# A change to a kernel

A Trainium2 kernel in raw Bass. Each change is traced through the code before it is run; then its result is given, and at the end why.

## The inputs

From the reference program:

~~~python
D_MODEL = 2048
BATCH = 1
SEQ = 128
DEPTH = 1
DEC_BATCH = 1
DEC_SEQ = 128
PAST_LEN = 128
GRID_W = 64
GLA_W = D_MODEL // 2
CONV_W = D_MODEL - GLA_W
GLA_HEADS = 4
DV_HEAD = GLA_W // GLA_HEADS
DK_HEAD = DV_HEAD // 2
GLA_DK = GLA_HEADS * DK_HEAD
GATE_RANK = 16
GATE_TAU = 16.0
CHUNK = 64
CONV_K = 31
N_EXPERTS = 16
N_GROUPS = 4
EXPERTS_PER_GROUP = N_EXPERTS // N_GROUPS
TOP_K = 2
MOE_FF = D_MODEL // 2
EXPERT_BLOCK = 128
DEEPNORM_ALPHA = (2 * DEPTH) ** 0.25
DEEPNORM_BETA = (8 * DEPTH) ** -0.25
EPS = 1e-5
V_START = 2 * GLA_DK
V_END = V_START + GLA_W
SPLIT_POINTS = (GLA_DK, 2 * GLA_DK, V_END, V_END + GLA_W, V_END + GLA_W + GATE_RANK, V_END + GLA_W + 2 * GATE_RANK)
IN_COLS = SPLIT_POINTS[-1] + 2 * CONV_W
kernel_name = 'hybrid_gla_conformer_moe_diffusion_step'
~~~

The reference program's inputs, by name, type and shape:

~~~text
x_prompt: float32 [1, 128, 2048]
x_sample: float32 [1, 128, 2048]
state_gla: float32 [1, 1, 2, 4, 128, 256]
c: float32 [1, 2048]
c_ctx: float32 [2048]
w_mod: float32 [1, 2048, 12288]
b_mod: float32 [1, 12288]
w_in: float32 [1, 2048, 5152]
w_gate_up: float32 [1, 2, 16, 512]
b_gate: float32 [1, 2, 512]
gla_norm_g: float32 [1, 1024]
w_dw: float32 [1, 31, 1024]
b_dw: float32 [1, 1024]
conv_ln_g: float32 [1, 1024]
conv_ln_b: float32 [1, 1024]
w_out: float32 [1, 2048, 2048]
ln1_g: float32 [1, 2048]
ln1_b: float32 [1, 2048]
ln2_g: float32 [1, 2048]
ln2_b: float32 [1, 2048]
w_router: float32 [2048, 16]
b_router: float32 [16]
w_e_gate: float32 [1, 16, 2048, 1024]
w_e_up: float32 [1, 16, 2048, 1024]
w_e_down: float32 [1, 16, 1024, 2048]
~~~

## The kernel

This version passes the check below. Parts that the changes do not touch are left out, as marked.

~~~python
from contextlib import ExitStack
import concourse.bass as bass
from concourse import mybir
ALU = mybir.AluOpType
ACT = mybir.ActivationFunctionType
F32 = mybir.dt.float32
I32 = mybir.dt.int32
U32 = mybir.dt.uint32
AX = mybir.AxisListType
P = 128
G = 2
D = 2048
KT = D // P
BANK = 512
NQ = D // BANK
HEADS, DK, DV = 4, 128, 256
# ... lines 17 to 30 left out
SLOTS = 8
DEEP = 12
UNIT = 2048
SEG_UNITS = KT
PASS_UNITS = 8
PASSES_IN = 5
PASS_COL = (4128, 3104, 0, 1024, 2048)
# ... lines 38 to 47 stand in the diff
C_SUM = C_SEL + 8 * P
# ... lines 49 to 53 left out
def hybrid_step(nc, x_prompt, x_sample, state_gla, c, c_ctx, w_mod, b_mod, w_in, w_gate_up, b_gate,
# ... lines 55 to 57 left out
    with ExitStack() as ctx:
# ... lines 59 to 61 left out
        def sem(name):
            return ctx.enter_context(nc.semaphore(name))
        ps = [ctx.enter_context(nc.psum_tensor(f"bank{i}", [P, BANK], F32)) for i in range(8)]
        ring = sb("ring", [P, SLOTS, UNIT])
        xres = sb("xres", [P, G, D])
        hT = sb("hT", [P, KT, G * P])
        arena = sb("arena", [P, 5 * 2048])
        work = sb("work", [P, 10720])
# ... lines 70 to 78 left out
        rt = sb("rt", [P, 14, 32])
        extra = sb("extra", [P, 4, NE * MAX_EXTRA])
        steps = sb("steps", [P, 5, NSTEP + 1], I32)
        def part(t, at, *dims):
            n = 1
            for d in dims:
                n *= d
            v = t[:, at:at + n]
            if len(dims) == 2:
                return v.rearrange("p (a b) -> p a b", a=dims[0])
            if len(dims) == 3:
                return v.rearrange("p (a b c) -> p a b c", a=dims[0], b=dims[1])
            return v
        modrow = part(late, 0, 4, BANK)
        lnrow = part(late, UNIT, 2, BANK)
        condT = part(late, UNIT + 1024, KT, 32)
# ... lines 95 to 105 left out
        wgu = part(arena, 5120, 2, BANK)
# ... lines 107 to 109 left out
        h2 = part(arena, 0, G, D)
        g2b = part(arena, 4096, G, D)
        g1b = part(arena, 4096, G, D)
        yf = part(arena, 8192, D)
        kTt = part(work, 0, 2, HEADS, P)
        kdec = part(work, 1024, 2, BANK)
        attnT = part(work, 2048, 2, HEADS, P)
        qTt = part(work, 3072, 2, HEADS, P)
        smid = part(work, 4096, 2, HEADS, DV)
        sig = part(work, 4096, G, 1024)
        s0 = part(work, 6144, 2, HEADS, DV)
# ... lines 121 to 127 stand in the diff
        XT = part(work, 0, KT, CAP)
        hs = part(work, 2048, 2, BANK)
        hh = part(work, 3072, 2, BANK)
        lng = part(work, 4096, D)
        lnb = part(work, 6144, D)
        junk = part(work, 8192, BANK)
        hT8 = part(work, 8192, FT, P)
        hTs = part(work, 8192, 4, 2 * ONE)
        places = part(work, 9216, 4 * P)
        place3 = part(work, 10560, P)
        hTs3 = part(work, 8704, 4, 2 * ONE)
# ... lines 139 to 147 left out
        before = const[:, C_BEFORE:C_BEFORE + P]
# ... lines 149 to 158 left out
        slot = [sem(f"slot{i}") for i in range(DEEP)]
        used = sem("weights_used")
        s_zero = sem("zeroed")
        s_const, s_rows, s_tap, s_wz, s_wgu, s_s0, s_wr, s_bmod, s_ln, s_lnb, s_ln2 = [
            sem(n) for n in ("const_in", "rows_in", "taps_in", "wz_in", "wgu_in", "s0_in", "router_in",
                             "bmod_in", "ln1_in", "ln1_bcast_in", "ln2_bcast_in")]
        s_sum = sem("sum_columns_in")
        s_cond, s_ident, cond_ps = [sem(n) for n in ("cond_in", "ident_in", "cond_ps")]
        s_x = [sem("x_prompt_in"), sem("x_sample_in")]
        silu_c = sem("cond_silu")
        rows_ps, tap_ps, cond_rdy, tap_rdy, xpos = [sem(n) for n in (
            "rows_ps", "tap_ps", "cond_ready", "tap_ready", "pos_added")]
        xT_ps, xT_ev, part_ev, col_ps, bcol_rdy, col_rdy, h_dve, h_act = [sem(n) for n in (
# ... lines 172 to 177 stand in the diff
        uT_ps, uT_ev, conv_c, back_ps, back_var, back_sd, back_ev = [sem(n) for n in (
            "uT_ps", "uT_evacuated", "conv_chain", "conv_back_ps", "conv_var", "conv_sd", "conv_normed")]
        a_ps, a_exp, a_rdy, at_ps, at_ev, kv_ps, kv_ev, kv2_ps, o_ps, o_sq, o_rdy = [sem(n) for n in (
            "decays_ps", "decays_exp", "qk_decayed", "attn_ps", "attn_masked", "kv_ps", "state_mid", "kv2_ps",
            "o_ps", "o_rms", "o_ready")]
        fin_rdy, state_out = sem("final_state_ready"), sem("state_out")
        yT_ps, yT_ev, cT_ps, cT_ev = [sem(n) for n in ("yT_ps", "yT_evacuated", "cT_ps", "cT_evacuated")]
        g1_in, mod2_in, row2, g1_row, mod2_row = [sem(n) for n in (
            "g1_broadcast", "ln1_mod_broadcast", "ln1_mod_rows", "g1_rows_kept", "ln1_mod_rows_kept")]
        m_ev, half_out, ln_v, ln_s, xn_rdy, h2_rdy, h2T_ps, h2T_v, h2T_s, lg_ps = [sem(n) for n in (
            "m_evacuated", "out_proj_prompt", "ln1_var", "ln1_sd", "x_normed", "h2_ready", "h2T_ps", "h2T_dve", "h2T_act", "logits_ps")]
        lmax, lexp, sel_rdy, rk_ps, tab_rdy = [sem(n) for n in (
            "logit_max", "logit_exp", "selected", "rank_ps", "steps_ready")]
        dch, ach = sem("dve_chain"), sem("act_chain")
        st_sel, st_gath, st_wTp, st_wN, st_xv, st_cmb, st_add = [sem(n) for n in (
            "step_selected", "step_gather_ps", "step_wT_ps", "step_wT", "step_x", "step_combine_ps", "step_added")]
        bk_a, bk_v, bk_hTp, bk_hT, bk_y = [sem(n) for n in (
            "block_gate", "block_up", "block_hT_ps", "block_hT", "block_y")]
        places_rdy, g2_row, g2_in = [sem(n) for n in ("places_ready", "g2_rows_kept", "g2_broadcast")]
        x1_rdy, added, t_var, t_sd, out_s = [sem(n) for n in (
            "x1_ready", "all_steps_added", "tail_var", "tail_sd", "out_done")]
        t_out = [sem("y_prompt_ready"), sem("y_sample_ready")]
        pch = sem("pool_chain")
        wmod2, win2, wout2 = w_mod[0], w_in[0], w_out[0]
# ... lines 202 to 208 stand in the diff
            eng.wait_ge(tab_rdy, 1)
# ... lines 210 to 222 left out
        block = ctx.enter_context(nc.Block())
# ... lines 224 to 238 stand in the diff
                        unit(ring[:, n % SLOTS, :].rearrange("p (i n) -> p i n", i=4),
                             wmod2[u * 512:(u + 1) * 512, s * D + qb * BANK:s * D + (qb + 1) * BANK]
                             .rearrange("(i p) n -> p i n", i=4))
            def wide_pass(w, col, us=range(PASS_UNITS), seg=None, kt0=0):
                for i, u in enumerate(us):
                    unit(ring[:, n % SLOTS, :].rearrange("p (i n) -> p i n", i=2),
# ... lines 245 to 248 left out
            for qb in range(1, NQ):
# ... lines 250 to 258 left out
            def expert(t, e, first=False):
                for i in range(STEP_UNITS):
                    sl = i % DEEP
                    r = i // 2
                    if i < 16:
                        w = w_e_gate if i % 2 == 0 else w_e_up
                        src = w[0, e, r * 256:(r + 1) * 256, :].rearrange("(i p) n -> p i n", i=2)
                        dst = buffer(sl).rearrange("p (i n) -> p i n", i=2)
                    else:
# ... lines 268 to 280 stand in the diff
            sp.wait_ge(tab_rdy, 2)
            with sp.Fori(0, MAX_EXTRA) as j:
                go = sp.value_load(steps[0:1, 3, bass.ds(j + NE, 1)], min_val=0, max_val=1)
                eo = sp.value_load(steps[0:1, 0, bass.ds(j + NE, 1)], min_val=0, max_val=NE - 1)
                with sp.If(go > 0):
                    expert(j + NE, eo)
        @block.gpsimd
        def _(pool):
            for t in (condT[:, :, :], modrow[:, :, :], lnrow[:, :, :], wgu, attnT, uT):
                nc.gpsimd.memset(t, 0.0).then_inc(s_zero, 1)
            nc.gpsimd.memset(zT, 1.0).then_inc(s_zero, 1)
            def gates(g):
                for d in range(2):
# ... lines 294 to 305 stand in the diff
            pool.wait_ge(tab_rdy, 2)
            for g in range(G):
                nc.gpsimd.tensor_tensor(xres[:, g, :], xres[:, g, :], lng, ALU.mult).then_inc(pch, 1)
            for g in range(G):
                pool.wait_ge(pch, g + 1)
                nc.gpsimd.tensor_tensor(xres[:, g, :], xres[:, g, :], lnb, ALU.add).then_inc(x1_rdy, 1)
# ... lines 312 to 315 left out
        def _(act):
            n = 0
            def link(ins):
                nonlocal n
                n += 1
                ins.then_inc(ach, 1)
                act.wait_ge(ach, n)
# ... lines 323 to 332 left out
            act.dma_start(rows[56:88, :], r128(b_mod[0, 0:2 * D])).then_inc(s_rows, 16)
# ... lines 334 to 337 left out
            for kt in range(KT):
                q, j = divmod(kt, NQ)
                act.wait_ge(col_rdy, q + 1)
                nc.scalar.activation(hT[:, kt, P:2 * P], hT[:, kt, P:2 * P], ACT.Identity,
                                     bias=modcol[:, 0, q, j, 1:2], scale=modcol[:, 1, q, j, 1:2]).then_inc(h_act, 1)
            act.dma_start(wz, win2[:, Z_COL:Z_COL + 32].rearrange("(k p) n -> p k n", p=P)).then_inc(s_wz, 16)
            act.dma_start(const[:, P:C_SEL], table[:, P:C_SEL]).then_inc(s_const, 16)
            act.dma_start(const[:, C_SUM + 2:C_END], table[:, C_SUM + 2:C_END]).then_inc(s_const, 16)
            act.dma_start(taprow[0:TAPS, :], w_dw[0]).then_inc(s_tap, 16)
            act.dma_start(taprow[TAPS:TAPS + 1, :], b_dw).then_inc(s_tap, 16)
            act.wait_ge(s_zero, 7)
            mod_rows = b_mod[0].rearrange("(s q j) -> q s j", q=NQ, j=BANK)
            for g in range(G):
                act.dma_start(modrow[g:97 + g:32, :, :], mod_rows[:, 2:6, :]).then_inc(s_bmod, 16)
            for i, w in enumerate((ln1_g, ln1_b)):
                for g in range(G):
                    act.dma_start(lnrow[g:97 + g:32, i, :], w[0].rearrange("(q j) -> q j", q=NQ)).then_inc(s_ln, 16)
            for d in range(2):
                act.dma_start(wgu[RANK * d:RANK * d + RANK, d, :], w_gate_up[0, d]).then_inc(s_wgu, 16)
            act.dma_start(wgu[2 * RANK:2 * RANK + 1, :, :], b_gate).then_inc(s_wgu, 16)
            def evac(p, dst, func):
                act.wait_ge(used, pass_end(p))
                for g in range(G):
                    for hf in range(2):
                        nc.scalar.activation(dst[:, g, hf * BANK:(hf + 1) * BANK],
# ... lines 363 to 369 left out
            def gates(g, banks):
                if g == 0:
                    act.wait_ge(gate_rdy, 2)
                for d in range(2):
                    dst = gg[:, g, d, :]
                    act.wait_ge(gate_ps, 2 * (1 - g) + d + 1)
                    nc.scalar.activation(grelu[:, d, :], ps[banks[d]][:, :], ACT.Relu, scale=-1.0).then_inc(gate_out, 1)
                    link(nc.scalar.activation(dst, ps[banks[d]][:, :], ACT.Abs))
                    link(nc.scalar.activation(dst, dst, ACT.Exp, scale=-1.0))
# ... lines 379 to 396 stand in the diff
                for g in range(G):
                    act.dma_start(scratch[place, g].rearrange("(q j) -> q j", q=NQ),
                                  modrow[g:97 + g:32, place, :]).then_inc(signal, 16)
# ... lines 400 to 413 stand in the diff
                                         ACT.Exp).then_inc(a_exp, 1)
# ... lines 415 to 467 left out
            for g in range(G):
                for q in range(NQ):
                    act.dma_start(g2q[32 * q:32 * q + 32, g, :],
                                  scratch[3, g, q * BANK:(q + 1) * BANK].partition_broadcast(32)).then_inc(g2_in, 16)
            act.wait_ge(x1_rdy, 2)
            act.dma_start(lng, ln2_g[0].partition_broadcast(P)).then_inc(s_ln2, 16)
            act.dma_start(lnb, ln2_b[0].partition_broadcast(P)).then_inc(s_ln2, 16)
            def up_done(t):
                act.wait_ge(used, t * STEP_UNITS + (PRE_UNITS + 16))
            def down_done(t):
                act.wait_ge(used, t * STEP_UNITS + (PRE_UNITS + 24))
            def one(t):
                up_done(t)
                nc.scalar.copy(hs[:, 0, :], ps[0][:, :]).then_inc(bk_a, 1)
                act.wait_ge(bk_hTp, t * 3 + 1)
# ... lines 483 to 517 left out
        def _(pe):
            n = 0
            mm = nc.tensor.matmul
            tr = nc.tensor.transpose
            def arrive():
                pe.wait_ge(slot[n % SLOTS], 16 * (n // SLOTS + 1))
# ... lines 524 to 526 left out
            def seg_units(bank, kts):
                nonlocal n
                for kt in kts:
                    arrive()
                    for q in range(NQ):
                        last = mm(ps[bank][seg_slice(q), :], condT[:, kt, :],
# ... lines 533 to 538 stand in the diff
                    if qb:
                        pe.wait_ge(part_ev, 2 * qb - 1 + s)
                    elif s:
                        x_transposed(0)
                    for u in range(4):
                        arrive()
                        for i in range(4):
                            last = mm(ps[4 + s][seg_slice(i), :], condT[:, 4 * u + i, :],
                                      ring[:, n % SLOTS, i * BANK:(i + 1) * BANK], start=(u == 0), stop=(u == 3))
                        last.then_inc(used, 1)
                        n += 1
            def x_transposed(g):
# ... lines 551 to 554 left out
                for b in range(4):
                    if g:
                        pe.wait_ge(xT_ev, b + 1)
                    for i in range(4):
                        kt = 4 * b + i
# ... lines 560 to 571 left out
            def wide_pass(bank, us=range(PASS_UNITS), before=None, after=None):
                nonlocal n
                for u in us:
                    arrive()
                    for i in range(2):
                        kt = 2 * u + i
# ... lines 578 to 584 left out
                    last.then_inc(used, 1)
# ... lines 586 to 612 left out
            pe.wait_ge(col_rdy, NQ)
# ... lines 614 to 616 left out
            def gates(g, banks):
                for d in range(2):
                    mm(ps[banks[d]][:, :], zT[:, g * P:(g + 1) * P], wgu[:, d, :], start=True, stop=True).then_inc(gate_ps, 1)
# ... lines 620 to 629 left out
            for p in range(1, PASSES_IN):
                def free_bank(k):
# ... lines 632 to 639 left out
                    if p == 3 and k == 0:
# ... lines 641 to 655 stand in the diff
                        pe.wait_ge(s_wgu, 48)
# ... lines 657 to 664 stand in the diff
                        else:
                            pe.wait_ge(back_ev, 1)
                        for cc in range(CC):
                            last = tr(ps[BACK_BANKS[g][cc // 4]][:, (cc % 4) * P:(cc % 4 + 1) * P], convacc[:, cc, g, :], ident)
# ... lines 669 to 673 left out
            def segment_part(k):
                seg_units(0, range((0, 3, 6, 9, 12)[k], (3, 6, 9, 12, 16)[k]))
            def decays(gi, g):
# ... lines 677 to 683 stand in the diff
                for d in range(2):
                    for h in range(HEADS):
                        last = mm(ps[2 + d][:, h * P:(h + 1) * P], gg[:, g, d, h * P:(h + 1) * P], incl[d],
                                  start=True, stop=True)
                    last.then_inc(a_ps, 1)
                for d in range(2):
                    mm(ps[4 + d][:, :], rest[d], gg[:, g, d, :], start=True, stop=True).then_inc(a_ps, 1)
                for i in range(2):
                    for h in range(HEADS):
                        last = tr(ps[6 + i][:, h * P:(h + 1) * P], qk[:, g, i * 512 + h * P:i * 512 + (h + 1) * P], ident)
                    last.then_inc(a_ps, 1)
# ... lines 695 to 710 left out
            def outputs(gi, g):
# ... lines 712 to 715 left out
                for h in range(HEADS):
# ... lines 717 to 723 left out
                    for i, (d, ch, st) in enumerate(parts):
                        r = slice(HALF * ch, HALF * ch + HALF)
                        last = mm(o[r, :], qTt[:, d, h, r], st[:, d, h, :], start=False,
# ... lines 727 to 729 left out
            def conv_transposed(i):
# ... lines 731 to 733 left out
                for k in range(4):
# ... lines 735 to 742 stand in the diff
            segment_part(1)
# ... lines 744 to 749 left out
            decays(1, 0)
# ... lines 751 to 757 left out
            for i in range(G * 8):
                g, kt = divmod(i, 8)
# ... lines 760 to 764 left out
            def h2_transposed(g):
                pe.wait_ge(h2_rdy, g + 1)
                for b in range(4):
                    if g:
                        pe.wait_ge((h2T_v, h2T_s)[b % 2], b // 2 + 1)
                    for i in range(4):
                        kt = 4 * b + i
# ... lines 772 to 782 left out
            for g in range(G):
                for u in range(PASS_UNITS):
                    at = (n + u) % SLOTS
                    pe.wait_ge(slot[at], 16 * ((n + u) // SLOTS + 1))
                    for i in range(2):
                        kt = 2 * u + i
# ... lines 789 to 794 left out
                    if g == 1:
                        last.then_inc(used, 1)
# ... lines 797 to 814 left out
            def unit_in(t, i):
                sl = i % DEEP
                pe.wait_ge(slot[sl], t * 32 + 16 * ((PRE_UNITS // SLOTS if sl < SLOTS else 0) + i // DEEP + 1))
# ... lines 818 to 824 left out
            def up(t, *parts, rest=False):
                pe.wait_ge(st_xv, t * 4 + 4)
                for i in range(16):
# ... lines 828 to 841 left out
                    for c0, rows, place in parts:
                        for k in range(2):
                            kt = 2 * (i // 2) + k
# ... lines 845 to 849 left out
                    last.then_inc(used, 1)
                pe.wait_ge(st_sel, t + 2)
            def down(t, *parts):
                pe.wait_ge(bk_hT, t * 2 + 2)
                for i in range(FT):
# ... lines 855 to 861 left out
                    last.then_inc(used, 1)
# ... lines 863 to 871 left out
            def one(t):
# ... lines 873 to 877 left out
                for j in range(G * NQ):
# ... lines 879 to 886 left out
                    mm(ps[j][:, :], wselT[r, g, :], yf[r, g * BANK:(g + 1) * BANK], start=True, stop=True).then_inc(st_cmb, 1)
# ... lines 888 to 903 left out
            def three(t):
# ... lines 905 to 917 left out
                for j in range(G * NQ):
# ... lines 919 to 922 left out
                    mm(ps[j][:, :], wselT3[r, g, :], yf[r, 2 * BANK:3 * BANK], start=False, stop=True).then_inc(st_cmb, 1)
            def four(t):
# ... lines 925 to 936 left out
                for j in range(G * NQ):
                    g, q = divmod(j, NQ)
                    mm(ps[j][:, :], wselT[:, g, :], yf[:, q * BANK:(q + 1) * BANK], start=True, stop=True).then_inc(st_cmb, 1)
# ... lines 940 to 947 left out
        def _(dve):
            n = 0
            v = nc.vector
            def link(ins):
                nonlocal n
                n += 1
                ins.then_inc(dch, 1)
                dve.wait_ge(dch, n)
            link(v.memset(small[:, 63:64], EPS))
            dve.wait_ge(s_zero, 1)
# ... lines 958 to 960 left out
            def part_out(qb, s):
                dve.wait_ge(used, (10 * qb - 2 if qb else 0) + 4 * (s + 1))
# ... lines 963 to 967 left out
            def x_out(g):
                if g:
                    dve.wait_ge(s_x[1], 32)
                    v.tensor_tensor(xres[:, 1, :], xres[:, 1, :], posb, ALU.add).then_inc(xpos, 1)
# ... lines 972 to 982 left out
            v.tensor_scalar(bcol[:, 1], ps[6][:, 72:88].rearrange("p (a c) -> p a c", a=NQ),
                            1.0, None, ALU.add).then_inc(bcol_rdy, 1)
            dve.wait_ge(bcol_rdy, 1)
            dve.wait_ge(xT_ev, 8)
            for qb in range(NQ):
# ... lines 988 to 990 left out
                v.tensor_tensor(modcol[:, :, qb], ps[6][:, 0:16].rearrange("p (s j c) -> p s j c", s=2, j=NQ),
                                bcol[:, :, qb].unsqueeze(3).broadcast_to([P, 2, NQ, G]), ALU.add).then_inc(col_rdy, 1)
                dve.wait_ge(col_rdy, qb + 1)
                for j in range(NQ):
# ... lines 995 to 1000 stand in the diff
            dve.wait_ge(xpos, 1)
            for i in range(4):
                g, hf = divmod(i, 2)
# ... lines 1004 to 1009 stand in the diff
                v.tensor_copy(uT[:, 4 * (i % 2):4 * (i % 2) + 4, g, PAD:PAD + P],
                              ps[U_BANKS[i]][:, :].rearrange("p (c t) -> p c t", c=4)).then_inc(uT_ev, 1)
            dve.wait_ge(uT_ev, 4)
            done = 0
            for c0 in range(0, CC, 2):
                for k in range(TAPS):
                    for cc in (c0, c0 + 1):
                        src = uT[:, cc, :, k:k + P]
                        if k == 0:
                            last = v.tensor_scalar(convacc[:, cc], src, tapT[:, cc, 0:1], tapT[:, cc, TAPS:TAPS + 1],
                                                   ALU.mult, ALU.add)
                        else:
                            dve.wait_ge(conv_c, done - 1)
                            last = v.scalar_tensor_tensor(convacc[:, cc], src, tapT[:, cc, k:k + 1], convacc[:, cc],
# ... lines 1024 to 1029 stand in the diff
                    link(v.bn_stats(stats[:, g, b, :], ps[BACK_BANKS[g][b]][:, :]))
                v.bn_aggr(small[:, 50 + 2 * g:52 + 2 * g], stats[:, g, 0:2, :]).then_inc(back_var, 1)
                dve.wait_ge(back_sd, g + 1)
                link(v.reciprocal(small[:, 34 + g:35 + g], small[:, 32 + g:33 + g]))
                for b in range(2):
                    last = v.tensor_scalar(cn[:, g, b * BANK:(b + 1) * BANK], ps[BACK_BANKS[g][b]][:, :],
# ... lines 1036 to 1038 left out
            def gla(gi, g):
                for d in range(2):
# ... lines 1041 to 1048 left out
                    dve.wait_ge(a_ps, 6 * gi + 6)
                    v.tensor_tensor(kTt[:, d], ps[7][:, :].rearrange("p (h t) -> p h t", h=HEADS), kTt[:, d],
# ... lines 1051 to 1056 stand in the diff
                                      ps[2 + d][:, :].rearrange("p (h t) -> p h t", h=HEADS)).then_inc(at_ev, 1)
                if g == 1:
                    dve.wait_ge(s_s0, 16)
                    dve.wait_ge(cT_ps, 4)
                    for i in range(8):
                        d, h = divmod(i, HEADS)
                        dve.wait_ge(kv_ps, i // 2 + 1)
                        v.scalar_tensor_tensor(smid[:, d, h, :], s0[:, d, h, :], decay[:, d, d, h:h + 1],
                                               ps[4 + i // 2][:, (i % 2) * DV:(i % 2 + 1) * DV],
                                               ALU.mult, ALU.add).then_inc(kv_ev, 1)
                else:
                    dve.wait_ge(kv_ev, 12)
                    for i in range(8):
                        d, h = divmod(i, HEADS)
                        dve.wait_ge(kv2_ps, i // 2 + 1)
                        v.scalar_tensor_tensor(s0[:, d, h, :], smid[:, d, h, :], decay[:, d, 1 - d, h:h + 1],
                                               ps[4 + i // 2][:, (i % 2) * DV:(i % 2 + 1) * DV],
                                               ALU.mult, ALU.add).then_inc(fin_rdy, 1)
# ... lines 1075 to 1080 left out
            def segment_in(s, bank, units):
                dve.wait_ge(used, units)
                v.tensor_tensor(modrow[:, s - 2, :], ps[bank][:, :], modrow[:, s - 2, :], ALU.add).then_inc(seg_dve, 1)
            dve.wait_ge(ev[4], 4)
            gla(0, 1)
            dve.wait_ge(s_bmod, 32)
            segment_in(4, 0, pass_end(4) + 1 + SEG_UNITS)
            gla(1, 0)
            for i in range(4):
                g, b = divmod(i, 2)
                dve.wait_ge(yT_ps, i + 1)
                v.tensor_tensor(hT[:, 4 * b:4 * b + 4, g * P:(g + 1) * P],
                                ps[2 + i][:, :].rearrange("p (k t) -> p k t", k=4),
# ... lines 1094 to 1100 stand in the diff
            dve.wait_ge(g1_in, 32)
            def evacuate(p, g):
                nonlocal n
                for hf in range(2):
# ... lines 1105 to 1108 left out
                    dve.wait_ge(m_ev, 4 * p + 2 * g + hf + 1)
# ... lines 1110 to 1123 stand in the diff
                dve.wait_ge(ln_s, g + 1)
# ... lines 1125 to 1129 left out
                v.scalar_tensor_tensor(h2[:, g, :], h2[:, g, :], small[:, 42 + g:43 + g], B2b[:, g, :],
                                       ALU.mult, ALU.add).then_inc(h2_rdy, 1)
# ... lines 1132 to 1144 left out
            v.tensor_scalar(places[:, 3 * P:4 * P], iota, float(CAP), None, ALU.add).then_inc(places_rdy, 1)
# ... lines 1146 to 1209 left out
            v.tensor_scalar(steps[:, 1, 0:NE], rt[:, 10, 0:NE], 1.0, None, ALU.add).then_inc(tab_rdy, 1)
# ... lines 1211 to 1239 left out
            def add(t):
                for j in range(8):
# ... lines 1242 to 1244 left out
                    v.tensor_tensor(xres[:, g, cs], ps[j][:, :], xres[:, g, cs], ALU.add).then_inc(st_add, 1)
            gained = [hs[:, 0, :], hs[:, 1, :], hh[:, 0, :], hh[:, 1, :]]
            def gain_add(t):
                dve.wait_ge(pch, 2 * G)
                dve.wait_ge(g2_in, 16 * (G + G * NQ))
                for j in range(9):
# ... lines 1251 to 1255 left out
                    if j:
                        g, q = divmod(j - 1, 4)
                        cs = slice(q * BANK, (q + 1) * BANK)
                        dve.wait_ge(st_add, t * 8 + (8 + j))
# ... lines 1260 to 1266 stand in the diff
                dve.wait_ge(bk_a, t * 3 + 3)
                v.tensor_tensor(hTs, hs[:, 1, 0:256].rearrange("p (c s) -> p c s", c=4),
# ... lines 1269 to 1275 stand in the diff
                add(t)
            def two(t):
# ... lines 1278 to 1280 left out
                gathered(t + 1, 0)
# ... lines 1282 to 1288 stand in the diff
                e = dve.value_load(steps[0:1, 0, bass.ds(t, 1)], min_val=0, max_val=NE - 1)
                weigh(wsel3, e, place3).then_inc(bk_v, 1)
                dve.wait_ge(st_wTp, t + 1)
                v.tensor_copy(wselT3, ps[4][:, 256:512].rearrange("p (g t) -> p g t", g=G))
                weights_next(t)
                dve.wait_ge(bk_a, t * 3 + 1)
                v.tensor_tensor(hh[:, 0, :], hs[:, 0, :], ps[1][:, :], ALU.mult).then_inc(bk_v, 1)
                dve.wait_ge(used, t * STEP_UNITS + (PRE_UNITS + 16))
                v.tensor_copy(hh[:, 1, :], ps[3][:, :]).then_inc(bk_v, 1)
                gathered(t + 1, 0)
                dve.wait_ge(bk_hTp, t * 3 + 1)
                v.tensor_copy(hT8[:, 0:4, :], ps[0][:, :].rearrange("p (c s) -> p c s", c=4)).then_inc(bk_hT, 1)
                dve.wait_ge(bk_hTp, t * 3 + 3)
                dve.wait_ge(bk_a, t * 3 + 3)
                v.tensor_tensor(hTs3, hs[:, 1, 0:256].rearrange("p (c s) -> p c s", c=4),
                                ps[3][:, 0:256].rearrange("p (c s) -> p c s", c=4), ALU.mult).then_inc(bk_hT, 1)
                gathered(t + 1, 1)
                dve.wait_ge(used, t * STEP_UNITS + (PRE_UNITS + 24))
                v.tensor_copy(yf[:, BANK:2 * BANK], ps[1][:, :]).then_inc(bk_y, 2)
                gain_add(t)
            def four(t):
                weights_next(t)
# ... lines 1311 to 1314 left out
                for hf in range(2):
                    dve.wait_ge(bk_hTp, t * 3 + 2 * hf + 1)
# ... lines 1317 to 1323 stand in the diff
            dve.wait_ge(places_rdy, 1)
            dve.wait_ge(tab_rdy, 1)
# ... lines 1326 to 1332 stand in the diff
            v.memset(small[:, 62:63], 0.0).then_inc(added, 1)
            dve.wait_ge(added, 1)
            for g in range(G):
                for q in range(NQ):
# ... lines 1337 to 1339 left out
            for g in range(G):
                dve.wait_ge(t_sd, g + 1)
                link(v.reciprocal(small[:, 42 + g:43 + g], small[:, 40 + g:41 + g]))
                for hf in range(2):
# ... lines 1344 to 1346 left out
                    v.scalar_tensor_tensor(xres[:, g, cs], xres[:, g, cs], small[:, 42 + g:43 + g], lnb[:, cs],
                                           ALU.mult, ALU.add).then_inc(t_out[g], 1)
# ... lines 1349 to 1381 left out
def kernel(**inputs):
# ... lines 1383 to 1389 left out
    for name, a in [(n, inputs[n]) for n in _INS] + [("table", table), ("pos", pos)]:
        a = _np.ascontiguousarray(a)
        arrays[f"in_{name}_dram"] = a
        args.append(nc.dram_tensor(f"in_{name}_dram", a.shape, _mybir.dt.from_np(a.dtype), kind="ExternalInput").ap())
    for i, (shape, dtype) in enumerate(_OUTS):
        dt = _mybir.dt.from_np(_np.dtype(dtype))
        args.append(nc.dram_tensor(f"out_{i}_dram", shape, dt, kind="ExternalOutput").ap())
# ... lines 1397 to 1399 left out
~~~

## The check

Each version is built for the chip and then run in the instruction-level simulator with its race detector on. The run must end, and the outputs must be finite and agree with the reference within bounds. A version can fail by a data race, a semaphore race, a deadlock, NaN or inf, wrong values, a read of memory that it has not written, or a refusal by the build. The simulator fills memory that was never written with NaN and refuses most reads of bytes that still belong to an earlier tile.

## Change 1, to the kernel above

~~~diff
--- before.py
+++ after.py
@@ -38,10 +38,12 @@
 Z_COL = 3072
 GATE_BANKS = {1: (1, 2), 0: (2, 3)}
 U_BANKS = (5, 6, 0, 5)
-BACK_BANKS = ((6, 0), (1, 6))
+BACK_BANKS = ((6, 0), (1, 0))
+SUM_BANK = 4
 H2T_BANKS = (0, 1, 2, 5)
 STEP_UNITS = 24
 PRE_UNITS = 6 * SEG_UNITS + (PASSES_IN + 2) * PASS_UNITS
+PE_UNITS = PRE_UNITS - SEG_UNITS
 MAX_EXTRA = G * P * 2 // (CAP + 1)
 NSTEP = NE + MAX_EXTRA
 C_ID, C_INCF, C_RESTF, C_INCB, C_RESTB, C_BEFORE, C_ONES, C_IOTA, C_SEL = [P * i for i in range(9)]
@@ -121,7 +123,8 @@
         UW = P + 2 * PAD
         uT = part(work, 8192, CC, G, UW)
         modpart = part(work, 0, 2, BANK)
-        grelu = part(work, 0, 2, BANK)
+        grelu = part(arena, 4096, 2, BANK)
+        segacc = part(work, 0, G, D)
         segrow = part(work, 3072, BANK)
         G2b = part(work, 0, G, D)
         B2b = part(work, 4096, G, D)
@@ -172,6 +175,7 @@
             "xT_ps", "xT_evacuated", "modpart_evacuated", "modcol_ps", "bcol_ready", "modcol_ready",
             "h1_prompt", "h1_sample")]
         seg_out, seg_add, seg_dve = [sem(n) for n in ("seg_out", "seg_added", "seg_evacuated")]
+        g1_acc, g1_ps, g1_add, col_one = [sem(n) for n in ("g1_products", "g1_sum_ps", "g1_added", "one_columns")]
         z_ps, z_ev, gate_ps, gate_out, gate_rdy = [sem(n) for n in (
             "z_ps", "z_evacuated", "gate_ps", "gate_out", "gate_ready")]
         ev = [sem(f"pass{i}_evacuated") for i in range(PASSES_IN)]
@@ -202,7 +206,7 @@
         def pass_bank(p, i):
             return (4 * p + i) % 7
         def pass_end(p):
-            return 2 * SEG_UNITS + PASS_UNITS + 2 * PASS_UNITS * p - (1 if p else 0)
+            return 2 * SEG_UNITS + PASS_UNITS * (1 + p) + max(0, PASS_UNITS * (p - 2) - 1)
         def seg_slice(q):
             return slice(32 * q, 32 * q + 32)
         def for_steps(eng, one, two, three, four):
@@ -224,15 +228,20 @@
         @block.sync
         def _(sp):
             n = 0
-            def unit(dst, src):
+            by_pe, by_dve = [], []
+            def unit(dst, src, dve_unit=False):
                 nonlocal n
                 if n >= SLOTS:
-                    sp.wait_ge(used, n - SLOTS + 1)
+                    if n - SLOTS in by_dve:
+                        sp.wait_ge(g1_acc, G * (by_dve.index(n - SLOTS) + 1))
+                    else:
+                        sp.wait_ge(used, by_pe.index(n - SLOTS) + 1)
+                (by_dve if dve_unit else by_pe).append(n)
                 sp.dma_start(dst, src).then_inc(slot[n % SLOTS], 16)
                 n += 1
             def segment(s, kts=range(KT)):
                 for kt in kts:
-                    unit(ring[:, n % SLOTS, :], wmod2[kt * P:(kt + 1) * P, s * D:(s + 1) * D])
+                    unit(ring[:, n % SLOTS, :], wmod2[kt * P:(kt + 1) * P, s * D:(s + 1) * D], s == 2)
             def first_mod(qb):
                 for s in range(2):
                     for u in range(4):
@@ -268,13 +277,13 @@
                         src = w_e_down[0, e, (i - 16) * P:(i - 15) * P, :]
                         dst = buffer(sl)
                     if first and i < SLOTS:
-                        sp.wait_ge(used, PRE_UNITS + i - SLOTS + 1)
+                        sp.wait_ge(used, PE_UNITS + i - SLOTS + 1)
                     elif first and i == SLOTS:
                         sp.wait_ge(lg_ps, 2)
                     elif first and i == SLOTS + 2:
                         sp.wait_ge(g2_row, 32)
                     elif not first or i >= DEEP:
-                        sp.wait_ge(used, t * STEP_UNITS + (PRE_UNITS + i - DEEP + 1))
+                        sp.wait_ge(used, t * STEP_UNITS + (PE_UNITS + i - DEEP + 1))
                     sp.dma_start(dst, src).then_inc(slot[sl], 16)
             for t in range(NE):
                 expert(t, t % NGRP * PER + t // NGRP, t == 0)
@@ -294,12 +303,13 @@
                     pool.wait_ge(gate_out, 4 * (1 - g) + 2 * d + 2)
                     nc.gpsimd.tensor_tensor(gg[:, g, d, :], gg[:, g, d, :], grelu[:, d, :], ALU.add).then_inc(gate_rdy, 1)
             def add_segment(s):
-                pool.wait_ge(seg_out, s - 1)
+                pool.wait_ge(seg_out, 1)
                 nc.gpsimd.tensor_tensor(modrow[:, s - 2, :], modrow[:, s - 2, :], segrow, ALU.add).then_inc(seg_add, 1)
             gates(1)
             pool.wait_ge(s_bmod, 32)
-            add_segment(2)
             gates(0)
+            pool.wait_ge(g1_ps, 1)
+            nc.gpsimd.memset(attnT, 0.0).then_inc(s_zero, 1)
             add_segment(3)
             pool.wait_ge(xn_rdy, 2)
             pool.wait_ge(s_lnb, 32)
@@ -379,18 +389,16 @@
                     nc.scalar.activation(dst, dst, ACT.Ln, bias=ones[:, 0:1]).then_inc(gate_out, 1)
             def segment_out(s):
                 act.wait_ge(used, pass_end(2 * s - 2) + 1)
-                if s == 3:
-                    act.wait_ge(seg_add, 1)
                 nc.scalar.copy(segrow, ps[7][:, :]).then_inc(seg_out, 1)
             gates(1, GATE_BANKS[1])
             evac(2, qk, ACT.Copy)
-            segment_out(2)
             gates(0, GATE_BANKS[0])
             evac(3, vv, ACT.Copy)
             for g in range(G):
                 act.wait_ge(back_var, g + 1)
                 nc.scalar.activation(small[:, 32 + g:33 + g], small[:, 51 + 2 * g:52 + 2 * g], ACT.Sqrt,
                                      bias=small[:, 63:64]).then_inc(back_sd, 1)
+            act.wait_ge(gate_rdy, 4)
             evac(4, rs, ACT.Silu)
             segment_out(3)
             def keep(place, signal):
@@ -400,14 +408,14 @@
             def broadcast(dst, place, signal):
                 for g in range(G):
                     act.dma_start(dst[:, g, :], scratch[place, g].partition_broadcast(P)).then_inc(signal, 16)
-            act.wait_ge(seg_add, 1)
+            act.wait_ge(g1_add, 1)
             keep(0, g1_row)
             for gi, g in enumerate((1, 0)):
                 if gi:
                     act.wait_ge(o_ps, 2)
                 else:
                     act.wait_ge(gate_rdy, 4)
-                    act.wait_ge(seg_add, 2)
+                    act.wait_ge(seg_add, 1)
                 for d in range(2):
                     act.wait_ge(a_ps, 6 * gi + 1 + d)
                     nc.scalar.activation(qTt[:, d], ps[2 + d][:, :].rearrange("p (h t) -> p h t", h=HEADS),
@@ -533,6 +541,9 @@
                                   ring[:, n % SLOTS, q * BANK:(q + 1) * BANK], start=(kt == 0), stop=(kt == KT - 1))
                     last.then_inc(used, 1)
                     n += 1
+            def skip_unit():
+                nonlocal n
+                n += 1
             def first_mod(qb):
                 nonlocal n
                 for s in range(2):
@@ -641,15 +652,26 @@
                         pe.wait_ge(uT_ev, 4)
                     if p == 4 and k == 0:
                         pe.wait_ge(gate_out, 8)
+                    if p == 4 and k == 2:
+                        pe.wait_ge(g1_add, 1)
                     if k == 3:
                         pe.wait_ge(ev[p - 1], 1)
                 def after(u):
                     s = 2 + (p - 1) // 2
-                    if u == 0 and p == 1:
+                    if u == 0 and p == 3:
                         pe.wait_ge(tap_rdy, 2)
-                    if u == 0 and p == 3:
-                        pe.wait_ge(seg_out, 1)
-                    seg_units(7, [8 * ((p - 1) % 2) + u])
+                    if p >= 3:
+                        seg_units(7, [8 * (p - 3) + u])
+                    else:
+                        skip_unit()
+                    if p == 3 and u == 4:
+                        pe.wait_ge(g1_acc, G * SEG_UNITS)
+                        pe.wait_ge(col_one, 1)
+                        for g in range(G):
+                            for q in range(NQ):
+                                last = mm(ps[SUM_BANK][seg_slice(q), :], rt[:, g, :], segacc[:, g, q * BANK:(q + 1) * BANK],
+                                          start=(g == 0), stop=(g == 1))
+                        last.then_inc(g1_ps, 1)
                     if p == 1 and u == 2:
                         pe.wait_ge(ev[0], 4)
                         pe.wait_ge(z_ev, 1)
@@ -657,8 +679,8 @@
                         gates(1, GATE_BANKS[1])
                     if p == 2 and u == 1:
                         u_transposed()
-                    if p == 4 and u in (1, 4):
-                        g = (u - 1) // 3
+                    if p == 4 and u in (4, 7):
+                        g = (u - 4) // 3
                         if g == 0:
                             pe.wait_ge(ev[3], 4)
                             pe.wait_ge(conv_c, TAPS * CC)
@@ -677,7 +699,7 @@
                 if gi == 0:
                     pe.wait_ge(gate_rdy, 4)
                     pe.wait_ge(ev[4], 4)
-                    pe.wait_ge(seg_out, 2)
+                    pe.wait_ge(seg_out, 1)
                 else:
                     pe.wait_ge(o_rdy, 4)
                     pe.wait_ge(kv_ev, 8)
@@ -735,8 +757,8 @@
                     cc = 4 * (i % 2) + k
                     last = tr(ps[1][:, k * P:(k + 1) * P], cn[:, g, cc * P:(cc + 1) * P], ident)
                 last.then_inc(cT_ps, 1)
+            decays(0, 1)
             pe.wait_ge(back_ev, 2)
-            decays(0, 1)
             conv_transposed(0)
             segment_part(0)
             conv_transposed(1)
@@ -995,6 +1017,26 @@
                     kt = NQ * qb + j
                     v.tensor_scalar(hT[:, kt, 0:P], hT[:, kt, 0:P], modcol[:, 1, qb, j, 0:1], modcol[:, 0, qb, j, 0:1],
                                     ALU.mult, ALU.add).then_inc(h_dve, 1)
+            link(v.memset(rt[:, 0:2, :], 0.0))
+            link(v.memset(rt[:, 0, 0:1], 1.0))
+            v.memset(rt[:, 1, 1:2], 1.0).then_inc(col_one, 1)
+            made = 0
+            def seg_product(kt):
+                nonlocal made
+                unit = 2 * SEG_UNITS + PASS_UNITS + 2 * kt + 1
+                dve.wait_ge(slot[unit % SLOTS], 16 * (unit // SLOTS + 1))
+                w = ring[:, unit % SLOTS, :]
+                for g in range(G):
+                    if kt == 0:
+                        last = v.tensor_scalar(segacc[:, g, :], w, condT[:, kt, g:g + 1], None, ALU.mult)
+                    else:
+                        dve.wait_ge(g1_acc, made - 1)
+                        last = v.scalar_tensor_tensor(segacc[:, g, :], w, condT[:, kt, g:g + 1], segacc[:, g, :],
+                                                      ALU.mult, ALU.add)
+                    last.then_inc(g1_acc, 1)
+                    made += 1
+            for kt in range(8):
+                seg_product(kt)
             dve.wait_ge(tap_ps, 1)
             v.tensor_copy(tapT[:, :, :], ps[7][:, 0:256].rearrange("p (c k) -> p c k", c=CC)).then_inc(tap_rdy, 1)
             dve.wait_ge(used, pass_end(1))
@@ -1004,6 +1046,8 @@
                 dve.wait_ge(ev[0], i + 1)
                 cs = slice(hf * BANK, (hf + 1) * BANK)
                 v.tensor_tensor(uu[:, g, cs], ps[pass_bank(1, i)][:, :], sig[:, g, cs], ALU.mult).then_inc(ev[1], 1)
+            seg_product(8)
+            seg_product(9)
             for i in range(4):
                 g = i // 2
                 dve.wait_ge(uT_ps, i + 1)
@@ -1024,6 +1068,12 @@
                                                           ALU.mult, ALU.add)
                         last.then_inc(conv_c, 1)
                         done += 1
+                        if done % 6 == 0 and done <= 36:
+                            seg_product(9 + done // 6)
+                        if done == 180:
+                            dve.wait_ge(s_bmod, 32)
+                            dve.wait_ge(g1_ps, 1)
+                            v.tensor_tensor(modrow[:, 0, :], ps[SUM_BANK][:, :], modrow[:, 0, :], ALU.add).then_inc(g1_add, 1)
             for g in range(G):
                 dve.wait_ge(back_ps, g + 1)
                 for b in range(2):
@@ -1051,6 +1101,7 @@
                                     ALU.mult).then_inc(a_rdy, 1)
                     dve.wait_ge(a_exp, 6 * gi + 3 * d + 3)
                     v.tensor_tensor(kdec[:, d, :], qk[:, g, 512:1024], kdec[:, d, :], ALU.mult).then_inc(a_rdy, 2)
+                dve.wait_ge(s_zero, 8)
                 for d in range(2):
                     dve.wait_ge(at_ps, 2 * gi + d + 1)
                     v.copy_predicated(attnT[:, d], incl[d].bitcast(U32).unsqueeze(1).broadcast_to([P, HEADS, P]),
@@ -1094,7 +1145,7 @@
                                 gcol[:, 0, 4 * b:4 * b + 4].unsqueeze(2).broadcast_to([P, 4, P]), ALU.mult).then_inc(yT_ev, 1)
             dve.wait_ge(s_ln, 64)
             dve.wait_ge(seg_dve, 1)
-            dve.wait_ge(seg_add, 2)
+            dve.wait_ge(seg_add, 1)
             link(v.scalar_tensor_tensor(lnrow[:, 1, :], modrow[:, 2, :], 1.0, lnrow[:, 1, :], ALU.add, ALU.mult))
             link(v.scalar_tensor_tensor(modrow[:, 2, :], modrow[:, 2, :], 1.0, lnrow[:, 0, :], ALU.add, ALU.mult))
             v.tensor_tensor(modrow[:, 1, :], modrow[:, 1, :], lnrow[:, 1, :], ALU.add).then_inc(row2, 1)
@@ -1110,14 +1161,14 @@
                     link(v.scalar_tensor_tensor(xres[:, g, cs], xres[:, g, cs], ALPHA, g1b[:, g, cs], ALU.mult, ALU.add))
                     v.bn_stats(stats[:, g, q, :], xres[:, g, cs]).then_inc(dch, 1)
                     n += 1
-            dve.wait_ge(used, PRE_UNITS - SEG_UNITS - PASS_UNITS)
+            dve.wait_ge(used, PE_UNITS - SEG_UNITS - PASS_UNITS)
             evacuate(0, 0)
             evacuate(0, 1)
             for g in range(G):
                 if g == 0:
                     dve.wait_ge(half_out, 1)
                 else:
-                    dve.wait_ge(used, PRE_UNITS - SEG_UNITS)
+                    dve.wait_ge(used, PE_UNITS - SEG_UNITS)
                 evacuate(1, g)
                 dve.wait_ge(dch, n)
                 v.bn_aggr(small[:, 36 + 2 * g:38 + 2 * g], stats[:, g, :, :]).then_inc(ln_v, 1)
@@ -1260,7 +1311,7 @@
                         v.tensor_tensor(xres[:, g, cs], gained[(j - 1) % 4], xres[:, g, cs], ALU.add)
             def one(t):
                 weights_next(t)
-                dve.wait_ge(used, t * STEP_UNITS + (PRE_UNITS + 16))
+                dve.wait_ge(used, t * STEP_UNITS + (PE_UNITS + 16))
                 v.tensor_copy(hh[:, 0, :], ps[1][:, :]).then_inc(bk_v, 3)
                 gathered(t + 1, 0)
                 dve.wait_ge(bk_hTp, t * 3 + 3)
@@ -1269,7 +1320,7 @@
                                 ps[3][:, 0:256].rearrange("p (c s) -> p c s", c=4), ALU.mult).then_inc(bk_hT, 2)
                 gathered(t + 1, 1)
                 dve.wait_ge(g2_in, 16 * (G + G * NQ))
-                dve.wait_ge(used, t * STEP_UNITS + (PRE_UNITS + 24))
+                dve.wait_ge(used, t * STEP_UNITS + (PE_UNITS + 24))
                 for g in range(G):
                     v.tensor_tensor(yf[:, g * BANK:(g + 1) * BANK], ps[3][:, :], g2q[:, g, :], ALU.mult).then_inc(bk_y, 2)
                 dve.wait_ge(pch, 2 * G)
@@ -1282,7 +1333,7 @@
                 dve.wait_ge(bk_hTp, t * 3 + 3)
                 v.tensor_copy(hT8[:, 0:4, :], ps[2][:, :].rearrange("p (c s) -> p c s", c=4)).then_inc(bk_hT, 2)
                 gathered(t + 1, 1)
-                dve.wait_ge(used, t * STEP_UNITS + (PRE_UNITS + 24))
+                dve.wait_ge(used, t * STEP_UNITS + (PE_UNITS + 24))
                 v.tensor_copy(yf[:, BANK:2 * BANK], ps[3][:, :]).then_inc(bk_y, 2)
                 gain_add(t)
             def three(t):
@@ -1317,7 +1368,7 @@
                     v.tensor_copy(hT8[:, 4 * hf:4 * hf + 4, :],
                                   ps[hf][:, :].rearrange("p (c s) -> p c s", c=4)).then_inc(bk_hT, 1)
                 gathered(t + 1, 1)
-                dve.wait_ge(used, t * STEP_UNITS + (PRE_UNITS + 24))
+                dve.wait_ge(used, t * STEP_UNITS + (PE_UNITS + 24))
                 for q in range(2, 4):
                     v.tensor_copy(yf[:, q * BANK:(q + 1) * BANK], ps[2 + q][:, :]).then_inc(bk_y, 1)
                 gain_add(t)
@@ -1326,7 +1377,7 @@
             select_next(0)
             gathered(0, 0)
             gathered(0, 1)
-            segment_in(5, 3, PRE_UNITS)
+            segment_in(5, 3, PE_UNITS)
             v.memset(small[:, 62:63], 0.0).then_inc(st_add, 8)
             extra_steps()
             for_steps(dve, one, two, three, four)
~~~

### Trace

1. Hunks in order.
 - Constants: `BACK_BANKS` second pair becomes (1, 0); new `SUM_BANK = 4`; new `PE_UNITS = PRE_UNITS - SEG_UNITS`.
 - Layout: `grelu` moves to arena 4096; new `segacc` covers work 0 to 4096.
 - Semaphores `g1_acc, g1_ps, g1_add, col_one` are added, and `pass_end` is rewritten.
 - SP: `unit` releases segment 2 slots by `g1_acc`; `expert` waits move to `PE_UNITS`.
 - Pool: `add_segment(2)` goes; `attnT` is zeroed again after `g1_ps`.
 - ACT: `segment_out(2)` goes; a `gate_rdy` wait is added before `evac(4)`; `seg_add` counts fall by one; `keep(0)` waits on `g1_add`.
 - PE: `skip_unit`, the summing matmuls in bank 4, moved conv-back transposes, `decays(0, 1)` before `back_ev`.
 - DVE: `seg_product`, the one-columns in `rt`, the `g1_add` step, an `s_zero` 8 wait, and `PE_UNITS` in several `used` waits.

2. What does `used` count now? `skip_unit` does only `n += 1`, so 16 ring units no longer increment `used`. PRE_UNITS = 6·16 + 7·8 = 152 and PE_UNITS = 136. By hand: 32 for the first mod, 8 for pass 0 (40), 8 for pass 1 (48), 8 for pass 2 (56), 16 each for passes 3 and 4 (88), then segments 4 and 5 (32) and two output passes (16), giving 136. The constant agrees.

3. `pass_end`: p=0 gives 40; p=1 gives 48; p=2 gives 56 + max(0, −1) = 56; p=3 gives 64 + 7 = 71; p=4 gives 72 + 15 = 87. In pass 3 the eighth pass unit is the 15th of 16 increments, 56 + 15 = 71. `segment_out(3)` waits 88. All agree.

4. Ring release: segment 2's row tile kt sits at unit 40 + 2·kt + 1: 41 first, 55 at kt=7, 71 last. Unit 41 is slot 1 with count 16·6 = 96, which is what `16 * (unit // SLOTS + 1)` gives. SP's unit 49 waits for `g1_acc` 2, unit 79 for `g1_acc` 32; `by_pe.index` gives the PE ordinal. DVE does kt 0 to 7 before waiting `used` 48, and unit 54's own slot wait is on unit 46, so no cycle is visible here. kt 8 and 9 (units 57, 59) precede the `uT` copies, and kt 10 to 15 come at done = 6 to 36. PE's wait for `g1_acc` 32 in pass 3 is therefore reachable, and `g1_add` at done = 180 of 248 precedes the need at pass 4, k = 2.

5. Does `dve.wait_ge(g1_acc, made - 1)` cover the read-modify-write? At kt=1, g=0, made is 2, and the wait is for 1, the kt=0, g=0 result. Each accumulator's previous write is two products back, so the same-engine dependency has its semaphore.

6. Is `segacc` clear of other users? It overlays, among others, `kTt`, `kdec`, `attnT`, `qTt` and `segrow`. `segrow` is written after `used` 88, past the summing matmuls in PE order. `attnT` is zeroed after `g1_ps`, and the `s_zero` 8 wait orders DVE's `copy_predicated`.
 The start is less clear: Pool's first `attnT` memset is the fifth `s_zero` increment, and `segacc[:, 1, :]` writes those bytes at kt=0. The printed DVE wait is only `s_zero` 1. The slot wait leads back through SP to `used` 34, and ACT's `s_zero` 7 wait reaches DVE through `ev[0]`, which comes after the products 0 to 7. Lines 958 to 960 and 586 to 616 are left out, so an order may exist there. This stays a possible race.

7. Bank 4: pass 2 uses banks (8+i)%7 = 1, 2, 3, 4; pass 3 uses 5, 6, 0, 1; pass 4 uses 2, 3, 4, 5. The sum in pass 3 follows pass 2's bank 4, and pass 4, k = 2 waits for `g1_add`. Whether `ev[2]` reaches 4 before the sum lies partly in left-out lines. The summing operands are written: `rt[:, 0:2, :]` is zeroed, with one column each set, before `col_one`. `start=(g == 0)` on each 32-row slice opens a separate quadrant, so groups do not clear each other.

8. `grelu` at arena 4096 to 5120 ends where `wgu` begins at 5120. ACT's new `gate_rdy` 4 wait orders Pool's last `grelu` read before `evac(4)`; the place of `rs` is left out.

9. Every reader of `used` in the expert steps must shift by 16. DVE `one`, `two` and `four` do, as does SP's `expert`. PE's `unit_in` counts slot DMAs, which still total 152 before the steps, so keeping `PRE_UNITS` is right there. ACT remains: `act.wait_ge(used, t * STEP_UNITS + (PRE_UNITS + 16))` in `up_done` and `PRE_UNITS + 24` in `down_done`. No hunk touches them. DVE `three` also keeps `PRE_UNITS + 16` and `PRE_UNITS + 24`.

10. Follow t = 0 in `one`. PE's `up` adds 16, so `used` reaches 136 + 16 = 152. ACT's first act is `up_done(0)`, which waits 152 + 16 = 168. Can PE reach 168? The next increments are in `down(0)`, which first waits `bk_hT` 2. DVE's `one` raises `bk_hT` only after `dve.wait_ge(bk_a, t * 3 + 3)`, and ACT's `one` raises `bk_a` only after `up_done`. So `used` stays at 152 and ACT, DVE and PE wait on each other. Even all of step 0 would end at 160, below 168.

11. Does another kind of step escape? DVE `three` waits `bk_a` `t * 3 + 1` and `+ 3`, and itself waits `used` 168 before its second `bk_v`. ACT's bodies for two, three and four are left out, but `up_done` and `down_done` are the printed helpers for them, and 16 experts pass through this. A middle step, t = 8, has the same gap: ACT waits 192 + 168 = 360 while that step ends at 192 + 160 = 352.

12. Weighing: the stale `PRE_UNITS` in `up_done` is off by exactly the 16 skipped units, and stops the first step that uses it on every schedule. The early `attnT` memset against `segacc` is only possible, because deciding lines are left out, though it would be met sooner. The forecast is that the run halts in the expert steps, with ACT waiting for a `used` value that PE cannot reach.

Verdict before the run: it deadlocks (chance of passing: 3 in 100).

### Result

The version failed with a data race.

~~~text
RaceCondition: Single-core race (core 0)
WRITE(work) without proper synchronization with prior op WRITE(work) which is Pool instruction #9, but this WRITE is only synchronized with Pool instructions through #5.
Prior Instruction I-1292 :  PL Memset out=[dt.float32@work_set+2048:[[10720, 128], [1, 1024]]] mode=Const constant=0  update:S[zeroed]++1
Current Instruction I-4247 : DVE TensorScalarPtr out=[dt.float32@work_set+2048:[[10720, 128], [1, 2048]]] in=[dt.float32@ring_set+2048:[[16384, 128], [1, 2048]], dt.float32@late_set+3073:[[4096, 128], [1, 1]]] op0=AluOpType.mult reverse0=False op1=AluOpType.bypass reverse1=False apply_transpose=False is_tensor_scalar_addr=False is_scalar_tensor_tensor=False is_tensor_tensor_scan=False negate_second_output=False  update:S[g1_products]++1
~~~

## Trying a fix

Step 6 raised this as possible: I-1292, Pool #9, is the first `attnT` memset, and I-4247 the kt=0, g=1 product, ordered only through Pool #5. DVE must wait for that memset. Steps 9 to 11's stale `PRE_UNITS` waits are mended too.

~~~diff
--- before.py
+++ after.py
@@ -482,7 +482,7 @@
             act.dma_start(lnb, ln2_b[0].partition_broadcast(P)).then_inc(s_ln2, 16)
             def up_done(t):
-                act.wait_ge(used, t * STEP_UNITS + (PRE_UNITS + 16))
+                act.wait_ge(used, t * STEP_UNITS + (PE_UNITS + 16))
             def down_done(t):
-                act.wait_ge(used, t * STEP_UNITS + (PRE_UNITS + 24))
+                act.wait_ge(used, t * STEP_UNITS + (PE_UNITS + 24))
             def one(t):
                 up_done(t)
@@ -1036,4 +1036,5 @@
                     last.then_inc(g1_acc, 1)
                     made += 1
+            dve.wait_ge(s_zero, 7)
             for kt in range(8):
                 seg_product(kt)
@@ -1345,5 +1346,5 @@
                 dve.wait_ge(bk_a, t * 3 + 1)
                 v.tensor_tensor(hh[:, 0, :], hs[:, 0, :], ps[1][:, :], ALU.mult).then_inc(bk_v, 1)
-                dve.wait_ge(used, t * STEP_UNITS + (PRE_UNITS + 16))
+                dve.wait_ge(used, t * STEP_UNITS + (PE_UNITS + 16))
                 v.tensor_copy(hh[:, 1, :], ps[3][:, :]).then_inc(bk_v, 1)
                 gathered(t + 1, 0)
@@ -1355,5 +1356,5 @@
                                 ps[3][:, 0:256].rearrange("p (c s) -> p c s", c=4), ALU.mult).then_inc(bk_hT, 1)
                 gathered(t + 1, 1)
-                dve.wait_ge(used, t * STEP_UNITS + (PRE_UNITS + 24))
+                dve.wait_ge(used, t * STEP_UNITS + (PE_UNITS + 24))
                 v.tensor_copy(yf[:, BANK:2 * BANK], ps[1][:, :]).then_inc(bk_y, 2)
                 gain_add(t)
~~~

Pool's seven opening memsets wait for nothing, so `s_zero` 7 cannot block DVE, and the eighth increment follows `g1_ps`, hence the products. With `PE_UNITS`, step 0 waits for 152 and 160, which PE reaches. The remaining risk lies in left-out lines: another stale `used` count, the arena's earlier holder under `grelu`, or bank 4's order against `ev[2]`. A pass is more likely than not. Chance of passing: 75 in 100.

The patched version passed the check.

The run confirms that the missing order is gone and that the step counts let it end; the patched version was not run on a chip. It cures the race and keeps the whole change. "DVE must wait for that memset" is too strong: that first clear, repeated after `g1_ps`, could go instead, if the `s_zero` counts of 7 and 8 fell by one with it. Waiting for 7 rather than 5 also orders the `uT` and `zT` clears. No run tested the `PE_UNITS` hunks alone.

## Why change 1 failed

A clear and a later write of the same bytes on another engine need a chain of waits that leads from the clear to the write, directly or through other engines. Before the change, DVE's printed `attnT` write came after `dve.wait_ge(ev[4], 4)`, likely raised by ACT past its `s_zero` 7 wait.

The Trainium skill's architecture overview calls unsynced concurrent access a real hazard. On a chip, a late memset could erase half of group 1's first product, though a delay that long is not run.

The trace in hindsight. Step 6 found the pair and the bytes, then left it as "a possible race". Step 12 ranked it below the hang while noting that it "would be met sooner". The reason given was that deciding lines are left out. The detector judges by missing order, whatever the timing, so an unordered pair of conflicting writes on two engines fails at the later write.

The printed routes already pointed to the race: DVE's `s_zero` 1, SP's `used` 34, and ACT's `act.wait_ge(s_zero, 7)` placed below its `h_act` loop. None of them is seen to carry the fifth memset to DVE before kt=0, and the run shows that the left-out lines do not either.

The second fault, in steps 9 to 11, is sound by count, but no run reached it: the race stopped the first version, and the patched version uses `PE_UNITS` in `up_done`, `down_done` and `three`. Step 11 is wrong on one detail: in `three` the `used` wait stands before the third printed `bk_v` increment, not the second, because `weigh` makes the first. The counts of steps 2 to 4 hold on recount.

To carry over. When a change lays a new buffer over bytes that another engine reads or writes earlier, such as a clear at start, follow the semaphores from that access to the first new write. If no chain of waits joins the two, treat the pair as the first failure, ahead of any later hang.
